# A change to a kernel

A Trainium2 kernel in Tile for eight cores. Each change is traced through the code before it is run; then its result is given, and at the end why.

## The inputs

From the reference program:

~~~python
D_MODEL = 1024
BATCH = 1
SEQ = 256
DEPTH = 1
HEAD_DIM = 64
RWKV_HEADS = 8
RWKV_WIDTH = RWKV_HEADS * HEAD_DIM
DECAY_LORA = 64
AAA_LORA = 64
GATE_LORA = 128
RWKV_PROJ_WIDTH = 3 * RWKV_WIDTH + DECAY_LORA + AAA_LORA + GATE_LORA
GN_EPS = 64e-5
MOBA_HEADS = 8
MOBA_WIDTH = MOBA_HEADS * HEAD_DIM
MOBA_BLOCK = 256
MOBA_TOP_K = 3
MOBA_Q_CHUNK = 64
IN_WIDTH = RWKV_PROJ_WIDTH + 3 * MOBA_WIDTH + 2 * D_MODEL
N_EXPERTS = 32
EXPERT_TOP_K = 4
D_FF = D_MODEL
SWIGLU_LIMIT = 7.0
SWIGLU_ALPHA = 1.702
RMS_EPS = 1e-5
GATE_NEG = -1e30
kernel_name = "hybrid_rwkv7_moba_moe_adaln_block"
_drawn_inputs = setup_float32
def setup_float32(seed: int = 0) -> dict:
    key = jax.random.key(0)
    ks = jax.random.split(key, 32)
    D, F, E = D_MODEL, D_FF, N_EXPERTS
    nrm = lambda k, shape, s: jax.random.normal(k, shape, jnp.float32) * s
    return {
        "x": nrm(ks[0], (BATCH, SEQ, D), 1.0),
        "c": nrm(ks[1], (BATCH, D), 1.0),
        "w_ada": nrm(ks[2], (D, 6 * D), D ** -0.5),
        "b_ada": nrm(ks[3], (6 * D,), 0.02),
        "norm1_g": 1.0 + nrm(ks[4], (D,), 0.02),
        "w_in": nrm(ks[5], (D, IN_WIDTH), D ** -0.5),
        "rwkv_mu": jax.random.uniform(ks[6], (RWKV_PROJ_WIDTH,), jnp.float32),
        "rwkv_w0": jax.random.uniform(ks[7], (RWKV_WIDTH,), jnp.float32, -6.0, -1.0),
        "rwkv_w2": nrm(ks[8], (DECAY_LORA, RWKV_WIDTH), 0.1 * DECAY_LORA ** -0.5),
        "rwkv_a0": nrm(ks[9], (RWKV_WIDTH,), 0.5),
        "rwkv_a2": nrm(ks[10], (AAA_LORA, RWKV_WIDTH), 0.1 * AAA_LORA ** -0.5),
        "rwkv_g2": nrm(ks[11], (GATE_LORA, RWKV_WIDTH), GATE_LORA ** -0.5),
        "rwkv_k_k": 0.85 + nrm(ks[12], (RWKV_WIDTH,), 0.02),
        "rwkv_k_a": 1.0 + nrm(ks[13], (RWKV_WIDTH,), 0.02),
        "rwkv_r_k": nrm(ks[14], (RWKV_HEADS, HEAD_DIM), 0.1),
        "rwkv_ln_w": 1.0 + nrm(ks[15], (RWKV_WIDTH,), 0.02),
        "rwkv_ln_b": nrm(ks[16], (RWKV_WIDTH,), 0.02),
        "w_branch_a": nrm(ks[17], (RWKV_WIDTH, D), RWKV_WIDTH ** -0.5),
        "w_branch_b": nrm(ks[18], (MOBA_WIDTH, D), MOBA_WIDTH ** -0.5),
        "w_out": nrm(ks[19], (D, D), D ** -0.5),
        "norm2_g": 1.0 + nrm(ks[20], (D,), 0.02),
        "router_w": nrm(ks[21], (D, E), D ** -0.5),
        "router_b": nrm(ks[22], (E,), 0.01),
        "exp_w_gate": nrm(ks[23], (E, D, F), D ** -0.5),
        "exp_b_gate": nrm(ks[24], (E, F), 0.02),
        "exp_w_up": nrm(ks[25], (E, D, F), D ** -0.5),
        "exp_b_up": nrm(ks[26], (E, F), 0.02),
        "exp_w_down": nrm(ks[27], (E, F, D), F ** -0.5),
        "exp_b_down": nrm(ks[28], (E, D), 0.02),
        "normf_g": 1.0 + nrm(ks[29], (D,), 0.02),
    }
def setup_float32(seed=0):
    import zlib
    import numpy as np
    out = dict(_drawn_inputs(seed))
    spreads = {}
    factors = {'rwkv_w2': 3.357,
     'rwkv_ln_w': 10.514,
     'rwkv_ln_b': 11.446,
     'router_b': 9.14,
     'exp_b_gate': 8.0,
     'exp_b_up': 21.741,
     'exp_b_down': 8.0,
     'normf_g': 26.751,
     'norm2_g': 4.015}
    for name, (base, spread) in spreads.items():
        noise = np.random.default_rng([zlib.crc32(name.encode()), seed]).standard_normal(out[name].shape)
        drawn = base * np.exp(spread * noise) if base else spread * noise
        out[name] = __import__('jax').numpy.asarray(drawn.astype(out[name].dtype))
    for name, factor in factors.items():
        out[name] = (out[name] * factor).astype(out[name].dtype)
    return out
def setup_inputs():
    return {k: jnp.asarray(v).astype(jnp.bfloat16) for k, v in setup_float32(0).items()}
~~~

## The kernel

This version passes the check below. Parts that the changes do not touch are left out, as marked.

~~~python
import math
from concourse import mybir
import concourse.bass as bass
AX = ("core_a", "core_b", "hbm")
BF = mybir.dt.bfloat16
F32 = mybir.dt.float32
OP = mybir.AluOpType
ACTF = mybir.ActivationFunctionType
AXL = mybir.AxisListType
CAP = 96
RING = 22
DEPTH = 3
GATE1, GATE2, GATE3 = 10, 13, 16
NEG = -1.0e30
RD = mybir.dt.float32r
FH = mybir.dt.float16
def input_shard_spec():
    return {
        "w_ada": (None, AX),
        "b_ada": (AX,),
        "rwkv_w0": (AX,),
        "rwkv_w2": (None, AX),
# ... lines 23 to 41 left out
def kernel(tc, ins, outs):
    nc = tc.nc
    out = outs[0]
    ENG = mybir.EngineType
    SYNC = mybir.DependencyInfo(mybir.DependencyClass.Sync, mybir.DependencyReason.DATA)
    V, S, G, T = nc.vector, nc.scalar, nc.gpsimd, nc.tensor
# ... lines 48 to 52 left out
    ):
        cnt = [0]
        cur = [ap_]
        def sb(shape, dt, name=None, pool=None):
            cnt[0] += 1
            return (pool or cur[0]).tile(shape, dt, name=name or f"t{cnt[0]}")
        def ps(shape=(128, 512), dt=F32):
            cnt[0] += 1
            return pp.tile(list(shape), dt, name=f"p{cnt[0]}", tag="bank")
# ... lines 62 to 72 left out
        ) as cc:
            def gather(i, dst, src):
                inc = cc.remote_dma_broadcast_einops(
                    dst[:], src[:], remote_sem=cc.sems[i], repeat="R p f -> S p R f"
                )
                cc.wait_inc(cc.sems[i], inc, acquire=[dst[:]])
# ... lines 79 to 85 left out
            def after(op, prev):
                tc.add_manual_dep(op.ins, prev.ins.name, SYNC, reason="order")
                return op
            def load(dst, src, eng=None):
                d = (eng or nc.sync).dma_start(out=dst, in_=src)
                if len(chain) >= DEPTH:
                    tc.add_manual_dep(d.ins, chain[-DEPTH].ins.name, SYNC, reason="pace")
                chain.append(d)
                return d
# ... lines 95 to 103 left out
            x_sb = sb([128, 2, 1024], BF, "x_sb", early)
# ... lines 105 to 117 left out
            wi = ins["w_in"].rearrange("(k p) f -> p k f", p=128)
            def load_w(dcol, scol, n):
                load(w_in[:, :, dcol : dcol + n], wi[:, :, scol])
            prb = sb([128, 10], BF, "prb", early)
# ... lines 122 to 144 left out
            for nm, e in order:
                src = ins[nm][e].rearrange("(k p) f -> p k f", p=128)
                for q in range(4):
                    t = rp.tile([128, 2, 1024], BF, name=f"w_{nm[4:]}_{e}_{q}", tag="wr")
                    wload.append(load(t[:], src[:, 2 * q : 2 * q + 2, :]))
                    wq[nm[4:], e, q] = t
            ones = sb([128, 128], BF, "ones", cp)
            G.memset(ones[:], 1.0)
            zero = sb([128, 128], BF, "zero", cp)
            G.memset(zero[:], 0.0)
            def tri(dst, src, op, base, cm, pat, fill=0.0):
                G.affine_select(
                    out=dst, in_=src, pattern=pat, compare_op=op, fill=fill, base=base,
                    channel_multiplier=cm,
                )
            ident = sb([128, 128], BF, "ident", cp)
            tri(ident[:], ones[:], OP.is_equal, 0, 1, [[-1, 128]])
            identh = sb([128, 128], FH, "identh", cp)
            V.tensor_copy(out=identh[:], in_=ident[:])
            identr = sb([128, 128], RD, "identr", cp)
            V.tensor_copy(out=identr[:], in_=ident[:])
            onesr = sb([128, 64], RD, "onesr", cp)
            V.tensor_copy(out=onesr[:], in_=ones[:, 0:64])
            m4 = sb([128, 4, 128], BF, "m4", cp)
            for j in (0, 2):
                tri(m4[:, j], ones[:], OP.is_gt, 0, -1, [[1, 128]])
                tri(m4[:, j + 1], ones[:], OP.is_ge, 0, -1, [[1, 128]])
            su = m4[:, 0]
            sl = sb([128, 128], BF, "sl", cp)
            tri(sl[:], ones[:], OP.is_gt, 0, 1, [[-1, 128]])
            def blockdiag(dst, src, b):
                nb = 128 // b
                d3 = dst.rearrange("p (n c) -> p n c", n=nb)
                s3 = src.rearrange("p (n c) -> p n c", n=nb)
                tri(d3, s3, OP.is_ge, 0, 1, [[-b, nb], [0, b]])
                tri(d3, d3, OP.is_ge, b - 1, -1, [[b, nb], [0, b]])
            mxn = sb([128, 2, 128], BF, "mxn", cp)
            blockdiag(mxn[:, 0], su, 16)
            blockdiag(mxn[:, 1], sl[:], 16)
            loff = sb([128, 128], BF, "loff", cp)
            G.tensor_tensor(out=loff[:], in0=sl[:], in1=mxn[:, 1], op=OP.subtract)
            negb = sb([128, 128], BF, "negb", cp)
            tri(negb[:], zero[:], OP.is_ge, 0, 1, [[-1, 128]], fill=NEG)
            negm = sb([128, 128], RD, "negm", cp)
            V.tensor_copy(out=negm[:], in_=negb[:])
            iot = sb([128, CAP], F32, "iot", cp)
            G.iota(iot[:], pattern=[[1, CAP]], base=0, channel_multiplier=0,
# ... lines 192 to 198 left out
            pw_ = ps()
            def warm(n, w=512, prev=None):
                for j in range(n):
                    op = T.matmul(pw_[:, 0:w], ident[:], m4[:].rearrange("p a t -> p (a t)")[:, 0:w], start=True, stop=True)
                    if prev is not None:
                        after(op, prev)
            pcr = ps((128, 8), BF)
            T.transpose(pcr[:], crow[:], ident[0:8, 0:8])
            c_sb = pcr[:]
            th0 = sb([128, 8], F32)
            th0_op = S.activation(out=th0[:], in_=c_sb, func=ACTF.Tanh, scale=0.5)
            sc2 = sb([128, 8], F32)
            V.scalar_tensor_tensor(out=sc2[:], in0=th0[:], scalar=1.0, in1=c_sb, op0=OP.add, op1=OP.mult)
# ... lines 212 to 216 left out
            for k in range(8):
                if k == 6:
                    ppr = ps((128, 32), BF)
                    T.transpose(ppr[:], prow[:], ident[0:32, 0:32])
                    par = sb([128, 32], F32, "par", ap_)
                    V.tensor_copy(out=par[:], in_=ppr[:])
                    n1g, b_ada, n2g = par[:, 8:16], par[:, 16:22], par[:, 22:30]
                for b in range(6):
                    T.matmul(
                        pm[:, 2 * b : 2 * b + 2], w_ada[:, k, b * 128 : (b + 1) * 128], scb[:, k],
                        start=(k == 0 and b == 0), stop=(k == 7), skip_group_check=True,
                    )
                if k in (1, 3):
                    warm(2)
            mod = sb([128, 6], F32)
            V.tensor_reduce(out=mod[:], in_=pm[:, 0:12].rearrange("p (b h) -> p b h", h=2), axis=AXL.X, op=OP.add)
            V.tensor_tensor(out=mod[:], in0=mod[:], in1=b_ada, op=OP.add)
            gather(0, mod_all, mod)
            def rstd_of(dst, ss, n, eps, eng=None):
                V.tensor_scalar(out=dst, in0=ss, scalar1=1.0 / n, scalar2=eps, op0=OP.mult, op1=OP.add)
                return G.tensor_tensor(out=dst, in0=dst, in1=nhalf[:, 0 : dst.shape[1]], op=OP.pow)
            ss1 = sb([128, 2], F32)
            junk = sb([128, 1024], BF, "junk", ap_)
            after(S.activation(out=junk[:], in_=x_sb[:, 0], func=ACTF.Square, accum_out=ss1[:, 0:1]), th0_op)
            junk2 = sb([128, 1024], BF)
            after(V.scalar_tensor_tensor(out=junk2[:], in0=x_sb[:, 1], scalar=1.0, in1=x_sb[:, 1], op0=OP.mult,
                                         op1=OP.mult, accum_out=ss1[:, 1:2]), scb_op)
            rs1 = sb([128, 2], F32)
            rs1_op = rstd_of(rs1[:], ss1[:], 1024.0, 1e-5)
            rkb = sb([64, 1], BF, "rkb", early)
            gsmall = lambda dst, src: after(nc.gpsimd.dma_start(out=dst, in_=src), rs1_op)
            lw = sb([128, 64], BF, "lw", early)
            gsmall(lw[0:64], ins["rwkv_w2"][:, :])
            gsmall(lw[64:128], ins["rwkv_a2"][:, :])
            g2w = sb([128, 64], BF, "g2w", early)
            gsmall(g2w[:], ins["rwkv_g2"][:, :])
            gsmall(rkb[:], ins["rwkv_r_k"].rearrange("a f -> f a"))
            lnw = sb([128, 64], BF, "lnw", early)
            lnb = sb([128, 64], BF, "lnb", early)
            gsmall(lnw[:], ins["rwkv_ln_w"][:].unsqueeze(0).broadcast_to([128, 64]))
            gsmall(lnb[:], ins["rwkv_ln_b"][:].unsqueeze(0).broadcast_to([128, 64]))
            rb = sb([1, 32], BF, "rb", ap_)
            gsmall(rb[:], ins["router_b"][:].unsqueeze(0))
            bgu = sb([64, 128], BF, "bgu", early)
            gsmall(bgu[0:32], ins["exp_b_gate"].rearrange("e (b p) -> (e b) p", p=128))
            gsmall(bgu[32:64], ins["exp_b_up"].rearrange("e (b p) -> (e b) p", p=128))
            gsmall(bdr[0:4], ins["exp_b_down"][:, :])
            nfg = sb([128, 128], BF, "nfg", ap_)
            gsmall(nfg[:], ins["normf_g"][:].unsqueeze(0).broadcast_to([128, 128]))
            dg1 = sb([128, 2, 128], FH)
            for i in range(2):
# ... lines 268 to 297 left out
            pop = {}
            def proj(j, prev=None):
                p = ps((128, 258))
                for k in range(8):
                    op = T.matmul(p[:], w_in[:, k, j * 128 : (j + 1) * 128], hT[:, k], start=(k == 0), stop=(k == 7))
                    if k == 0 and prev is not None:
                        after(op, prev)
                pop[j] = op
                return p
            def shift(p, j, dt=RD, prev=None):
                q = mid.tile([128, 256], F32, name="q", bufs=2)
                o = sb([128, 256], dt)
                q_op = S.activation(out=q[:], in_=p[:, 2:258], func=ACTF.Identity, scale=omu[:, j : j + 1])
                s_op = V.scalar_tensor_tensor(out=o[:], in0=p[:, 1:257], scalar=prm[:, j : j + 1], in1=q[:], op0=OP.mult,
                                              op1=OP.add)
                if prev is not None:
                    after(q_op, prev[0])
                    after(s_op, prev[1])
                return o
# ... lines 317 to 326 left out
            qA = mid.tile([128, 256], F32, name="q", bufs=2)
# ... lines 328 to 349 left out
            S.activation(out=km[:], in_=sa[:], func=ACTF.Identity, scale=hw[:, 2:3], bias=hw[:, 3:4])
            k2 = sb([64, 256], F32)
            G.tensor_tensor(out=k2[:], in0=km[:], in1=kf, op=OP.mult)
            c1 = -0.5 * math.exp(-0.5)
            Pe = sb([64, 2, 129], F32)
# ... lines 355 to 358 left out
            Pc = sb([64, 2, 129], F32)
            V.tensor_tensor(out=Pc[:], in0=Pe[:], in1=Pe[:, :, 64:65].broadcast_to([64, 2, 129]), op=OP.subtract)
            E1 = sb([64, 2, 129], F32)
            E2 = sb([64, 2, 129], F32)
            S.activation(out=E1[:], in_=Pc[:], func=ACTF.Exp, scale=c1)
            S.activation(out=E2[:], in_=Pc[:], func=ACTF.Exp, scale=-c1)
            dsc = sb([64, 1], F32)
            S.activation(out=dsc[:], in_=Pc[:, 0, 128:129], func=ACTF.Exp, scale=c1)
            E3 = sb([64, 129], F32)
            ex_op = S.activation(out=E3[:], in_=Pe[:, 1], func=ACTF.Exp, scale=c1)
            dgr = sb([128, 2, 128], RD)
            for c in range(2):
                V.tensor_scalar(out=dgr[:, c], in0=ident[:], scalar1=rnt[:, c : c + 1], scalar2=None, op0=OP.mult)
            rn = ps((64, 256))
            T.matmul(rn[:], onesr[:], dgr[:].rearrange("p c t -> p (c t)"), start=True, stop=True)
            kkn = sb([64, 256], F32)
            V.scalar_tensor_tensor(out=kkn[:], in0=kf, scalar=prm[0:64, 7:8], in1=rn[:], op0=OP.mult, op1=OP.mult)
            b2 = sb([64, 256], F32)
            V.scalar_tensor_tensor(out=b2[:], in0=sa[:], scalar=1.0, in1=kkn[:], op0=OP.add, op1=OP.mult)
            ASt = sb([64, 2, 128], FH)
            c2 = lambda t: t.rearrange("p (c t) -> p c t", c=2)
            AR = sb([64, 2, 2, 128], RD)
            bt = sb([64, 2, 128], RD)
            kt = sb([64, 2, 128], RD)
            V.scalar_tensor_tensor(out=AR[:, :, 0], in0=c2(kkn[:]), scalar=-1.0, in1=E1[:, :, 0:128], op0=OP.mult, op1=OP.mult)
            V.scalar_tensor_tensor(out=bt[:], in0=c2(b2[:]), scalar=0.5, in1=E2[:, :, 1:129], op0=OP.mult, op1=OP.mult)
            ar1_op = G.tensor_tensor(out=AR[:, :, 1], in0=c2(rf), in1=E1[:, :, 1:129], op=OP.mult)
            kt_op = V.tensor_tensor(out=kt[:], in0=c2(k2[:]), in1=E2[:, :, 1:129], op=OP.mult)
            pMs, pNs, X0, No, MT = [], [], [], [], []
            for c in range(2):
                pM = ps((128, 2, 256))
                arc = AR[:, c].rearrange("p a t -> p (a t)")
                pN = ps((128, 128))
                T.matmul(pM[:, 0], bt[:, c], arc, start=True, stop=True)
                T.matmul(pN[:], AR[:, c, 0], bt[:, c], start=True, stop=True)
                pMs.append(pM)
                pNs.append(pN)
            for c in range(2):
                pM_op = T.matmul(pMs[c][:, 1], kt[:, c], AR[:, c].rearrange("p a t -> p (a t)"), start=True, stop=True)
            for c in range(2):
                x0 = mid.tile([128, 3, 128], FH, name="xnl", bufs=4)
                V.tensor_tensor(out=x0[:, 0], in0=pMs[c][:, 0, 0:128], in1=mxn[:, 0], op=OP.mult)
                nx_op = V.tensor_tensor(out=x0[:, 1], in0=pNs[c][:], in1=mxn[:, 1], op=OP.mult)
                after(G.tensor_tensor(out=x0[:, 2], in0=x0[:, 0], in1=ident[:], op=OP.add), ar1_op)
                X0.append(x0)
            def evac(c, dst, src):
                if c == 0:
                    return V.tensor_copy(out=dst, in_=src)
                return S.activation(out=dst, in_=src, func=ACTF.Copy)
            mm = lambda o, l, r_: T.matmul(o, l, r_, start=True, stop=True)
            def mmacc(o, base, l, r_):
                T.matmul(o, ident[:], base, start=True, stop=False)
                T.matmul(o, l, r_, start=False, stop=True)
            eop = {}
            def rnd(fn, w, name):
                outs_ = []
                for c in range(2):
                    wc = w[c] if isinstance(w, tuple) else w
                    p = ps((128, wc))
                    fn(c, p)
                    o = mid.tile([128, 384], FH, name=name, bufs=4)
                    eop[len(eop)] = evac(c, o[:, 0:wc], p[:])
                    outs_.append(o)
                return outs_
            P0, P1, P2 = slice(0, 128), slice(128, 256), slice(256, 384)
            X0 = [x[:].rearrange("p a t -> p (a t)") for x in X0]
            def sq(A, c, p):
                mm(p[:, P0], A[c][:, P1], A[c][:, P0])
                return mm(p[:, P1], A[c][:, P0], A[c][:, P1])
            pes = []
            A1 = rnd(lambda c, p: pes.append(sq(X0, c, p)), 256, "xnl")
            a1_pe = pes[-1]
            for c in range(2):
                mt = sb([128, 3, 128], FH)
                mt_op = V.tensor_tensor(out=mt[:], in0=pMs[c][:].rearrange("p a (b t) -> p (a b) t", b=2)[:, 1:4],
                                        in1=m4[:, 1:4], op=OP.mult)
                MT.append(mt)
            after(mt_op, eop[0])
            rk = sb([64, 256], RD)
            rk_op = G.tensor_tensor(out=rk[:], in0=rf, in1=k2[:], op=OP.mult)
            after(rk_op, ar1_op)
            after(V.scalar_tensor_tensor(out=ASt[:, 0], in0=kkn[:, 128:256], scalar=-1.0, in1=E3[:, 0:128], op0=OP.mult,
                                         op1=OP.mult), nx_op)
            G.tensor_tensor(out=ASt[:, 1], in0=rf[:, 128:256], in1=E3[:, 1:129], op=OP.mult)
            vv = shift(pV, 2, FH, (ex_op, nx_op))
            xg = shift(pE, 4, F32, (ex_op, nx_op))
            pv = ps((128, 2, 128), FH)
            for c in range(2):
                after(T.transpose(pv[:, c], vv[:, c * 128 : (c + 1) * 128], identh[:]), pM_op)
            vt = sb([128, 2, 128], FH, "vt")
            S.activation(out=vt[:], in_=pv[:], func=ACTF.Copy)
            sg = sb([128, 256], F32)
            S.activation(out=sg[:], in_=xg[:], func=ACTF.Tanh, scale=0.5)
            sgb = sb([128, 256], FH)
            V.tensor_scalar(out=sgb[:], in0=sg[:], scalar1=0.5, scalar2=0.5, op0=OP.mult, op1=OP.add)
            rkw = sb([64, 2], RD)
            V.tensor_copy(out=rkw[:], in_=rkb[:].broadcast_to([64, 2]))
            pgb = ps((128, 2, 66))
            for c in range(2):
                pgb_op = T.matmul(pgb[:, c, 0:64], sgb[:, c * 128 : (c + 1) * 128], g2w[:], start=True, stop=True)
                T.matmul(pgb[:, c, 64:66], rk[:, c * 128 : (c + 1) * 128], rkw[:], start=True, stop=True)
            after(pgb_op, a1_pe)
            gbt = sb([128, 2, 66], F32)
            S.activation(out=gbt[:], in_=pgb[:], func=ACTF.Copy)
            vr = lambda c: vt[:, c, 0:64]
            lng = sb([128, 2, 64], F32)
            c2g = sb([128, 2, 64], F32)
            qT, kT = rr[64:128], kr[64:128]
            pS = ps((128, 384))
            T.matmul(pS[:, 0:128], qT[:, 0:128], kT[:, 0:128], start=True, stop=False)
            T.matmul(pS[:, 0:128], identr[:], negm[:], start=False, stop=True)
            T.matmul(pS[:, 128:384], qT[:, 128:256], kT[:], start=True, stop=False)
            T.matmul(pS[:, 256:384], identr[:], negm[:], start=False, stop=True)
            def lev2(c, p):
                mmacc(p[:, P2], X0[c][:, P2], A1[c][:, P1], X0[c][:, P2])
                sq(A1, c, p)
            A2 = rnd(lev2, 384, "xnl")
            for c in range(2):
                no = sb([128, 128], FH)
                after(V.tensor_tensor(out=no[:], in0=pNs[c][:], in1=loff[:], op=OP.mult), eop[2])
                No.append(no)
            def lev3(c, p):
                mmacc(p[:, P0], A2[c][:, P2], A2[c][:, P1], A2[c][:, P2])
                mm(p[:, P1], A2[c][:, P0], A2[c][:, P1])
            A3 = rnd(lev3, 256, "xnl")
            mx = sb([128, 2], F32)
            mx_ops = [V.reduce_max(out=mx[:, 0:1], in_=pS[:, 0:128], axis=AXL.X),
                      V.reduce_max(out=mx[:, 1:2], in_=pS[:, 128:384], axis=AXL.X)]
            nmx = sb([128, 2], F32)
            V.tensor_scalar(out=nmx[:], in0=mx[:], scalar1=-0.125, scalar2=None, op0=OP.mult)
            for op in mx_ops:
                after(op, eop[4])
            ex = sb([128, 384], F32)
            sm = sb([128, 2], F32)
            S.activation(out=ex[:, 0:128], in_=pS[:, 0:128], func=ACTF.Exp, scale=0.125, bias=nmx[:, 0:1], accum_out=sm[:, 0:1])
            S.activation(out=ex[:, 128:384], in_=pS[:, 128:384], func=ACTF.Exp, scale=0.125, bias=nmx[:, 1:2], accum_out=sm[:, 1:2])
            Dt = rnd(lambda c, p: mmacc(p[:], A3[c][:, P0], A3[c][:, P1], A3[c][:, P0]), 128, "xnl")
            rsm = sb([128, 2], F32)
            V.reciprocal(out=rsm[:], in_=sm[:])
            pr = sb([128, 384], FH)
            G.tensor_scalar(out=pr[:, 0:128], in0=ex[:, 0:128], scalar1=rsm[:, 0:1], scalar2=None, op0=OP.mult)
            G.tensor_scalar(out=pr[:, 128:384], in0=ex[:, 128:384], scalar1=rsm[:, 1:2], scalar2=None, op0=OP.mult)
            Z = []
            for c in range(2):
                pz = ps((128, 128))
                mm(pz[:, 0:64], MT[c][:, 1], vr(c))
                if c == 1:
                    mm(pz[:, 64:128], ASt[:, 0], ident[0:64, 0:64])
                z = sb([128, 128], FH)
                z_op = S.activation(out=z[:, 0 : 64 + 64 * c], in_=pz[:, 0 : 64 + 64 * c], func=ACTF.Copy)
                Z.append(z)
            U_op = z_op
            zw = (64, 128)
            ZW = (slice(256, 320), slice(256, 384))
            def lev5(c, p):
                mm(p[:, P0], No[c][:], Dt[c][:, P0])
                mm(p[:, P1], Dt[c][:, P0], No[c][:])
                mm(p[:, ZW[c]], Dt[c][:, P0], Z[c][:, 0 : zw[c]])
            B1 = rnd(lev5, (320, 384), "xnl")
            def lev6(c, p):
                mmacc(p[:, ZW[c]], B1[c][:, ZW[c]], B1[c][:, P0], B1[c][:, ZW[c]])
                sq(B1, c, p)
            B2 = rnd(lev6, (320, 384), "xnl")
            pP = ps((128, 3, 128), FH)
            for j in range(3):
                T.transpose(pP[:, j], pr[:, j * 128 : (j + 1) * 128], identh[:])
            pT = sb([128, 3, 128], FH)
            S.activation(out=pT[:], in_=pP[:], func=ACTF.Copy)
            VS = (slice(128, 192), slice(128, 256))
            def lev7(c, p):
                mmacc(p[:, VS[c]], B2[c][:, ZW[c]], B2[c][:, P0], B2[c][:, ZW[c]])
                mm(p[:, P0], B2[c][:, P1], B2[c][:, P0])
            B3 = rnd(lev7, (192, 256), "xnl")
            for c in range(2):
                l_op = V.tensor_tensor(out=lng[:, c], in0=gbt[:, c, 0:64], in1=lnw[:], op=OP.mult)
                after(l_op, eop[8])
                c_op = V.scalar_tensor_tensor(out=c2g[:, c], in0=vr(c), scalar=gbt[:, c, 64:65], in1=lnb[:],
                                       op0=OP.mult, op1=OP.add)
                after(c_op, eop[10])
                V.tensor_tensor(out=c2g[:, c], in0=c2g[:, c], in1=gbt[:, c, 0:64], op=OP.mult)
            xsl = sb([128, 2, 128], BF, "xsl", ap_)
            after(V.tensor_copy(out=xsl[:], in_=x_sb[:, :, bass.ds(vpid * 128, 128)]), U_op)
            pxt = ps((128, 2, 128), BF)
            for i in range(2):
                T.transpose(pxt[:, i], xsl[:, i], ident[:])
            xTs = sb([128, 256], BF, "xTs", ap_)
            S.activation(out=xTs[:], in_=pxt[:].rearrange("p i f -> p (i f)"), func=ACTF.Copy)
            pbt = ps((128, 64), BF)
            T.transpose(pbt[:], bgu[:], ident[0:64, 0:64])
            bT = sb([128, 64], F32, "bT", ap_)
            V.tensor_copy(out=bT[:, 0:32], in_=pbt[:, 0:32])
            V.tensor_scalar(out=bT[:, 32:64], in0=pbt[:, 32:64], scalar1=1.0, scalar2=None, op0=OP.add)
            pbk = ps((128, 2, 64))
            mm(pbk[:, 0], bt[:, 0], identr[0:64, 0:64])
            mm(pbk[:, 1], kt[:, 0], identr[0:64, 0:64])
            bkT = sb([128, 2, 64], BF)
            S.activation(out=bkT[:], in_=pbk[:], func=ACTF.Copy)
            U = rnd(lambda c, p: mmacc(p[:], B3[c][:, VS[c]], B3[c][:, P0], B3[c][:, VS[c]]), zw, "xnl")
            pst = ps((64, 64))
            T.matmul(pst[:], bkT[:, 1], vr(0), start=True, stop=False)
            T.matmul(pst[:], bkT[:, 0], U[0][:, 0:64], start=False, stop=True)
            st = sb([64, 64], FH)
            V.tensor_scalar(out=st[:], in0=pst[:], scalar1=dsc[:], scalar2=None, op0=OP.mult)
            pq = ps((64, 128))
            mm(pq[:], U[1][:, 64:128], MT[1][:, 0])
            qs = sb([64, 128], FH)
            V.tensor_tensor(out=qs[:], in0=pq[:], in1=ASt[:, 1], op=OP.add)
            pO = ps((128, 256))
            T.matmul(pO[64:128, 0:128], vt[:, 0, 64:128], pT[:, 0], start=True, stop=True)
            T.matmul(pO[64:128, 128:256], vt[:, 0, 64:128], pT[:, 1], start=True, stop=False)
            T.matmul(pO[64:128, 128:256], vt[:, 1, 64:128], pT[:, 2], start=False, stop=True)
            YP = sb([128, 256], FH, "YP")
            S.activation(out=YP[64:128], in_=pO[64:128], func=ACTF.Copy)
            pys, yns = [], []
            rv2 = sb([128, 2], F32)
            for c in range(2):
                py = ps((128, 64))
                T.matmul(py[:], MT[c][:, 2], vr(c), start=True, stop=False)
                T.matmul(py[:], MT[c][:, 0], U[c][:, 0:64], start=False, stop=(c == 0))
                if c == 1:
                    T.matmul(py[:], qs[:], st[:], start=False, stop=True)
                pys.append(py)
            for c in range(2):
                bs = sb([128, 6], F32)
                V.bn_stats(out=bs[:], in_=pys[c][:])
                ba = sb([128, 2], F32)
                V.bn_aggr(out=ba[:], in_=bs[:])
                V.tensor_scalar(out=rv2[:, c : c + 1], in0=ba[:, 1:2], scalar1=64e-5, scalar2=None, op0=OP.add)
                if c == 1:
                    G.tensor_tensor(out=rv2[:], in0=rv2[:], in1=nhalf[:], op=OP.pow)
                yn = sb([128, 64], F32)
                V.scalar_tensor_tensor(out=yn[:], in0=pys[c][:], scalar=ba[:, 0:1], in1=lng[:, c], op0=OP.subtract, op1=OP.mult)
                yns.append(yn)
            for c in range(2):
                ya = sb([128, 64], FH)
                V.scalar_tensor_tensor(out=ya[:], in0=yns[c][:], scalar=rv2[:, c : c + 1], in1=c2g[:, c], op0=OP.mult, op1=OP.add)
                pyt = ps((64, 128), FH)
                pyt_op = T.transpose(pyt[:], ya[:], identh[:])
                yp_op = V.tensor_copy(out=YP[0:64, c * 128 : (c + 1) * 128], in_=pyt[:])
            pF = proj(5, pyt_op)
            ta = sb([128, 256], F32, "ta", ap_)
            S.activation(out=ta[:], in_=pF[:, 2:258], func=ACTF.Tanh, scale=0.5)
            pG = proj(6, pyt_op)
            tb = sb([128, 256], F32, "tb", ap_)
            S.activation(out=tb[:], in_=pG[:, 2:258], func=ACTF.Tanh, scale=0.5)
            G2 = sb([128, 8], F32, "G2", ap_)
            V.scalar_tensor_tensor(out=G2[:], in0=mall[:, 32:40], scalar=1.0, in1=n2g, op0=OP.add, op1=OP.mult)
            sh2 = mall[:, 24:32]
            mb = sb([128, 24], FH, "mb", ap_)
            V.tensor_copy(out=mb[:], in_=mall[:, 24:48])
            own = sb([128, 2], F32, "own", ap_)
            V.tensor_scalar(out=own[:, 0:1], in0=mall[:, bass.ds(vpid + 16, 1)], scalar1=0.5, scalar2=None, op0=OP.mult)
            V.tensor_copy(out=own[:, 1:2], in_=G2[:, bass.ds(vpid, 1)])
            g1b = sb([128, 2], FH, "g1b", ap_)
            V.tensor_copy(out=g1b[:], in_=own[:])
            pg1 = ps((128, 2, 128))
            for j in range(2):
                pg1_op = T.matmul(pg1[:, j], g1b[:, j : j + 1].broadcast_to([128, 128]), ident[:], start=True, stop=True)
            after(pg1_op, pyt_op)
            gg = sb([128, 2, 128], F32, "gg", ap_)
            S.activation(out=gg[:], in_=pg1[:], func=ACTF.Copy)
            g1bc, g2c = gg[:, 0], gg[:, 1]
            g2bc = sb([128, 1024], F32, "g2bc", ap_)
# ... lines 622 to 715 left out
            gs0 = rot.tile([128, 2, CAP], BF, name="gs")
# ... lines 717 to 737 left out
            for e in range(4):
                gs = gs0 if e == 0 else rot.tile([128, 2, CAP], BF, name="gs")
# ... lines 740 to 742 left out
                hs = rot.tile([128, 8, CAP], BF, name="hs")
# ... lines 744 to 751 left out
                gt = rot.tile([128, 8, CAP], BF, name="gt")
                th = rot.tile([128, 8, CAP], BF, name="th")
                uu = rot.tile([128, 8, CAP], BF, name="uu")
# ... lines 755 to 777 left out
                g2s = rot.tile([128, 2, CAP], BF, name="g2s")
# ... lines 779 to 798 left out
            for e in range(4):
# ... lines 800 to 805 left out
                for h in range(2):
                    ysl = rot.tile([CAP, 512], BF, name=f"ysl{h}")
# ... lines 808 to 847 left out
~~~

## The check

Each version is built for the chip and then run in the instruction-level simulator with its race detector on. The run must end, and the outputs must be finite and agree with the reference within bounds. A version can fail by a data race, a semaphore race, a deadlock, NaN or inf, wrong values, a read of memory that it has not written, or a refusal by the build. The simulator fills memory that was never written with NaN and refuses most reads of bytes that still belong to an earlier tile. Tile gives a tile its slot at its first write; tiles of one tag take their slots in the order in which the code first writes them, while other ready work may be reordered; a deadlock over slots is found when the kernel is built.

## Change 1, to the kernel above

~~~diff
--- before.py
+++ after.py
@@ -163,6 +163,8 @@
             V.tensor_copy(out=identh[:], in_=ident[:])
             identr = sb([128, 128], RD, "identr", cp)
             V.tensor_copy(out=identr[:], in_=ident[:])
+            nid = sb([64, 64], BF, "nid", cp)
+            V.tensor_scalar(out=nid[:], in0=ident[0:64, 0:64], scalar1=-1.0, scalar2=None, op0=OP.mult)
             onesr = sb([128, 64], RD, "onesr", cp)
             V.tensor_copy(out=onesr[:], in_=ones[:, 0:64])
             m4 = sb([128, 4, 128], BF, "m4", cp)
@@ -226,11 +228,11 @@
                         pm[:, 2 * b : 2 * b + 2], w_ada[:, k, b * 128 : (b + 1) * 128], scb[:, k],
                         start=(k == 0 and b == 0), stop=(k == 7), skip_group_check=True,
                     )
-                if k in (1, 3):
-                    warm(2)
+                if k in (1, 3, 5, 7):
+                    warm(2 if k < 7 else 4)
             mod = sb([128, 6], F32)
             V.tensor_reduce(out=mod[:], in_=pm[:, 0:12].rearrange("p (b h) -> p b h", h=2), axis=AXL.X, op=OP.add)
-            V.tensor_tensor(out=mod[:], in0=mod[:], in1=b_ada, op=OP.add)
+            mod_op = V.tensor_tensor(out=mod[:], in0=mod[:], in1=b_ada, op=OP.add)
             gather(0, mod_all, mod)
             def rstd_of(dst, ss, n, eps, eng=None):
                 V.tensor_scalar(out=dst, in0=ss, scalar1=1.0 / n, scalar2=eps, op0=OP.mult, op1=OP.add)
@@ -242,7 +244,7 @@
             after(V.scalar_tensor_tensor(out=junk2[:], in0=x_sb[:, 1], scalar=1.0, in1=x_sb[:, 1], op0=OP.mult,
                                          op1=OP.mult, accum_out=ss1[:, 1:2]), scb_op)
             rs1 = sb([128, 2], F32)
-            rs1_op = rstd_of(rs1[:], ss1[:], 1024.0, 1e-5)
+            rs1_op = after(rstd_of(rs1[:], ss1[:], 1024.0, 1e-5), mod_op)
             rkb = sb([64, 1], BF, "rkb", early)
             gsmall = lambda dst, src: after(nc.gpsimd.dma_start(out=dst, in_=src), rs1_op)
             lw = sb([128, 64], BF, "lw", early)
@@ -370,7 +372,7 @@
             for c in range(2):
                 V.tensor_scalar(out=dgr[:, c], in0=ident[:], scalar1=rnt[:, c : c + 1], scalar2=None, op0=OP.mult)
             rn = ps((64, 256))
-            T.matmul(rn[:], onesr[:], dgr[:].rearrange("p c t -> p (c t)"), start=True, stop=True)
+            rn_op = T.matmul(rn[:], onesr[:], dgr[:].rearrange("p c t -> p (c t)"), start=True, stop=True)
             kkn = sb([64, 256], F32)
             V.scalar_tensor_tensor(out=kkn[:], in0=kf, scalar=prm[0:64, 7:8], in1=rn[:], op0=OP.mult, op1=OP.mult)
             b2 = sb([64, 256], F32)
@@ -384,6 +386,14 @@
             V.scalar_tensor_tensor(out=bt[:], in0=c2(b2[:]), scalar=0.5, in1=E2[:, :, 1:129], op0=OP.mult, op1=OP.mult)
             ar1_op = G.tensor_tensor(out=AR[:, :, 1], in0=c2(rf), in1=E1[:, :, 1:129], op=OP.mult)
             kt_op = V.tensor_tensor(out=kt[:], in0=c2(k2[:]), in1=E2[:, :, 1:129], op=OP.mult)
+            qT, kT = rr[64:128], kr[64:128]
+            pS = ps((128, 384))
+            ps_op = T.matmul(pS[:, 0:128], qT[:, 0:128], kT[:, 0:128], start=True, stop=False)
+            T.matmul(pS[:, 0:128], identr[:], negm[:], start=False, stop=True)
+            after(ps_op, rn_op)
+            ps_op = T.matmul(pS[:, 128:384], qT[:, 128:256], kT[:], start=True, stop=False)
+            T.matmul(pS[:, 256:384], identr[:], negm[:], start=False, stop=True)
+            after(ps_op, rn_op)
             pMs, pNs, X0, No, MT = [], [], [], [], []
             for c in range(2):
                 pM = ps((128, 2, 256))
@@ -401,6 +411,12 @@
                 nx_op = V.tensor_tensor(out=x0[:, 1], in0=pNs[c][:], in1=mxn[:, 1], op=OP.mult)
                 after(G.tensor_tensor(out=x0[:, 2], in0=x0[:, 0], in1=ident[:], op=OP.add), ar1_op)
                 X0.append(x0)
+            for c in range(2):
+                nf = sb([128, 128], F32)
+                S.activation(out=nf[:], in_=pNs[c][:], func=ACTF.Copy)
+                no = sb([128, 128], FH)
+                G.tensor_tensor(out=no[:], in0=nf[:], in1=loff[:], op=OP.mult)
+                No.append(no)
             def evac(c, dst, src):
                 if c == 0:
                     return V.tensor_copy(out=dst, in_=src)
@@ -428,71 +444,51 @@
             pes = []
             A1 = rnd(lambda c, p: pes.append(sq(X0, c, p)), 256, "xnl")
             a1_pe = pes[-1]
-            for c in range(2):
-                mt = sb([128, 3, 128], FH)
-                mt_op = V.tensor_tensor(out=mt[:], in0=pMs[c][:].rearrange("p a (b t) -> p (a b) t", b=2)[:, 1:4],
-                                        in1=m4[:, 1:4], op=OP.mult)
-                MT.append(mt)
-            after(mt_op, eop[0])
             rk = sb([64, 256], RD)
             rk_op = G.tensor_tensor(out=rk[:], in0=rf, in1=k2[:], op=OP.mult)
             after(rk_op, ar1_op)
-            after(V.scalar_tensor_tensor(out=ASt[:, 0], in0=kkn[:, 128:256], scalar=-1.0, in1=E3[:, 0:128], op0=OP.mult,
-                                         op1=OP.mult), nx_op)
+            G.tensor_tensor(out=ASt[:, 0], in0=kkn[:, 128:256], in1=E3[:, 0:128], op=OP.mult)
             G.tensor_tensor(out=ASt[:, 1], in0=rf[:, 128:256], in1=E3[:, 1:129], op=OP.mult)
-            vv = shift(pV, 2, FH, (ex_op, nx_op))
-            xg = shift(pE, 4, F32, (ex_op, nx_op))
+            vv = shift(pV, 2, FH, (ex_op, eop[0]))
             pv = ps((128, 2, 128), FH)
             for c in range(2):
-                after(T.transpose(pv[:, c], vv[:, c * 128 : (c + 1) * 128], identh[:]), pM_op)
+                after(T.transpose(pv[:, c], vv[:, c * 128 : (c + 1) * 128], identh[:]), a1_pe)
             vt = sb([128, 2, 128], FH, "vt")
             S.activation(out=vt[:], in_=pv[:], func=ACTF.Copy)
-            sg = sb([128, 256], F32)
-            S.activation(out=sg[:], in_=xg[:], func=ACTF.Tanh, scale=0.5)
-            sgb = sb([128, 256], FH)
-            V.tensor_scalar(out=sgb[:], in0=sg[:], scalar1=0.5, scalar2=0.5, op0=OP.mult, op1=OP.add)
-            rkw = sb([64, 2], RD)
-            V.tensor_copy(out=rkw[:], in_=rkb[:].broadcast_to([64, 2]))
-            pgb = ps((128, 2, 66))
-            for c in range(2):
-                pgb_op = T.matmul(pgb[:, c, 0:64], sgb[:, c * 128 : (c + 1) * 128], g2w[:], start=True, stop=True)
-                T.matmul(pgb[:, c, 64:66], rk[:, c * 128 : (c + 1) * 128], rkw[:], start=True, stop=True)
-            after(pgb_op, a1_pe)
-            gbt = sb([128, 2, 66], F32)
-            S.activation(out=gbt[:], in_=pgb[:], func=ACTF.Copy)
             vr = lambda c: vt[:, c, 0:64]
             lng = sb([128, 2, 64], F32)
             c2g = sb([128, 2, 64], F32)
-            qT, kT = rr[64:128], kr[64:128]
-            pS = ps((128, 384))
-            T.matmul(pS[:, 0:128], qT[:, 0:128], kT[:, 0:128], start=True, stop=False)
-            T.matmul(pS[:, 0:128], identr[:], negm[:], start=False, stop=True)
-            T.matmul(pS[:, 128:384], qT[:, 128:256], kT[:], start=True, stop=False)
-            T.matmul(pS[:, 256:384], identr[:], negm[:], start=False, stop=True)
+            pbk = ps((128, 2, 64))
+            after(mm(pbk[:, 0], bt[:, 0], identr[0:64, 0:64]), a1_pe)
+            mm(pbk[:, 1], kt[:, 0], identr[0:64, 0:64])
+            bkT = sb([128, 2, 64], BF)
+            S.activation(out=bkT[:], in_=pbk[:], func=ACTF.Copy)
             def lev2(c, p):
                 mmacc(p[:, P2], X0[c][:, P2], A1[c][:, P1], X0[c][:, P2])
                 sq(A1, c, p)
             A2 = rnd(lev2, 384, "xnl")
-            for c in range(2):
-                no = sb([128, 128], FH)
-                after(V.tensor_tensor(out=no[:], in0=pNs[c][:], in1=loff[:], op=OP.mult), eop[2])
-                No.append(no)
             def lev3(c, p):
                 mmacc(p[:, P0], A2[c][:, P2], A2[c][:, P1], A2[c][:, P2])
                 mm(p[:, P1], A2[c][:, P0], A2[c][:, P1])
             A3 = rnd(lev3, 256, "xnl")
+            for c in range(2):
+                mt = sb([128, 3, 128], FH)
+                mt_op = V.tensor_tensor(out=mt[:], in0=pMs[c][:].rearrange("p a (b t) -> p (a b) t", b=2)[:, 1:4],
+                                        in1=m4[:, 1:4], op=OP.mult)
+                after(mt_op, eop[2 + 2 * c])
+                MT.append(mt)
+            Dt = rnd(lambda c, p: mmacc(p[:], A3[c][:, P0], A3[c][:, P1], A3[c][:, P0]), 128, "xnl")
             mx = sb([128, 2], F32)
             mx_ops = [V.reduce_max(out=mx[:, 0:1], in_=pS[:, 0:128], axis=AXL.X),
                       V.reduce_max(out=mx[:, 1:2], in_=pS[:, 128:384], axis=AXL.X)]
             nmx = sb([128, 2], F32)
             V.tensor_scalar(out=nmx[:], in0=mx[:], scalar1=-0.125, scalar2=None, op0=OP.mult)
             for op in mx_ops:
-                after(op, eop[4])
+                after(op, eop[6])
             ex = sb([128, 384], F32)
             sm = sb([128, 2], F32)
             S.activation(out=ex[:, 0:128], in_=pS[:, 0:128], func=ACTF.Exp, scale=0.125, bias=nmx[:, 0:1], accum_out=sm[:, 0:1])
             S.activation(out=ex[:, 128:384], in_=pS[:, 128:384], func=ACTF.Exp, scale=0.125, bias=nmx[:, 1:2], accum_out=sm[:, 1:2])
-            Dt = rnd(lambda c, p: mmacc(p[:], A3[c][:, P0], A3[c][:, P1], A3[c][:, P0]), 128, "xnl")
             rsm = sb([128, 2], F32)
             V.reciprocal(out=rsm[:], in_=sm[:])
             pr = sb([128, 384], FH)
@@ -503,7 +499,7 @@
                 pz = ps((128, 128))
                 mm(pz[:, 0:64], MT[c][:, 1], vr(c))
                 if c == 1:
-                    mm(pz[:, 64:128], ASt[:, 0], ident[0:64, 0:64])
+                    mm(pz[:, 64:128], ASt[:, 0], nid[:])
                 z = sb([128, 128], FH)
                 z_op = S.activation(out=z[:, 0 : 64 + 64 * c], in_=pz[:, 0 : 64 + 64 * c], func=ACTF.Copy)
                 Z.append(z)
@@ -525,34 +521,30 @@
             pT = sb([128, 3, 128], FH)
             S.activation(out=pT[:], in_=pP[:], func=ACTF.Copy)
             VS = (slice(128, 192), slice(128, 256))
+            l7_pe = []
             def lev7(c, p):
                 mmacc(p[:, VS[c]], B2[c][:, ZW[c]], B2[c][:, P0], B2[c][:, ZW[c]])
-                mm(p[:, P0], B2[c][:, P1], B2[c][:, P0])
+                l7_pe.append(mm(p[:, P0], B2[c][:, P1], B2[c][:, P0]))
             B3 = rnd(lev7, (192, 256), "xnl")
-            for c in range(2):
-                l_op = V.tensor_tensor(out=lng[:, c], in0=gbt[:, c, 0:64], in1=lnw[:], op=OP.mult)
-                after(l_op, eop[8])
-                c_op = V.scalar_tensor_tensor(out=c2g[:, c], in0=vr(c), scalar=gbt[:, c, 64:65], in1=lnb[:],
-                                       op0=OP.mult, op1=OP.add)
-                after(c_op, eop[10])
-                V.tensor_tensor(out=c2g[:, c], in0=c2g[:, c], in1=gbt[:, c, 0:64], op=OP.mult)
-            xsl = sb([128, 2, 128], BF, "xsl", ap_)
-            after(V.tensor_copy(out=xsl[:], in_=x_sb[:, :, bass.ds(vpid * 128, 128)]), U_op)
-            pxt = ps((128, 2, 128), BF)
-            for i in range(2):
-                T.transpose(pxt[:, i], xsl[:, i], ident[:])
-            xTs = sb([128, 256], BF, "xTs", ap_)
-            S.activation(out=xTs[:], in_=pxt[:].rearrange("p i f -> p (i f)"), func=ACTF.Copy)
-            pbt = ps((128, 64), BF)
-            T.transpose(pbt[:], bgu[:], ident[0:64, 0:64])
-            bT = sb([128, 64], F32, "bT", ap_)
-            V.tensor_copy(out=bT[:, 0:32], in_=pbt[:, 0:32])
-            V.tensor_scalar(out=bT[:, 32:64], in0=pbt[:, 32:64], scalar1=1.0, scalar2=None, op0=OP.add)
-            pbk = ps((128, 2, 64))
-            mm(pbk[:, 0], bt[:, 0], identr[0:64, 0:64])
-            mm(pbk[:, 1], kt[:, 0], identr[0:64, 0:64])
-            bkT = sb([128, 2, 64], BF)
-            S.activation(out=bkT[:], in_=pbk[:], func=ACTF.Copy)
+            xg = shift(pE, 4, F32, (ex_op, eop[8]))
+            sg = sb([128, 256], F32)
+            S.activation(out=sg[:], in_=xg[:], func=ACTF.Tanh, scale=0.5)
+            sgb = sb([128, 256], FH)
+            G.tensor_scalar(out=sgb[:], in0=sg[:], scalar1=0.5, scalar2=0.5, op0=OP.mult, op1=OP.add)
+            rkw = sb([64, 2], RD)
+            G.tensor_copy(out=rkw[:], in_=rkb[:].broadcast_to([64, 2]))
+            pgb = ps((128, 2, 66))
+            for c in range(2):
+                pgb_op = T.matmul(pgb[:, c, 0:64], sgb[:, c * 128 : (c + 1) * 128], g2w[:], start=True, stop=True)
+                after(pgb_op, l7_pe[-1])
+                T.matmul(pgb[:, c, 64:66], rk[:, c * 128 : (c + 1) * 128], rkw[:], start=True, stop=True)
+            gbt = sb([128, 2, 66], F32)
+            S.activation(out=gbt[:], in_=pgb[:], func=ACTF.Copy)
+            for c in range(2):
+                l_op = G.tensor_tensor(out=lng[:, c], in0=gbt[:, c, 0:64], in1=lnw[:], op=OP.mult)
+                G.tensor_scalar(out=c2g[:, c], in0=vr(c), scalar1=gbt[:, c, 64:65], scalar2=None, op0=OP.mult)
+                G.tensor_tensor(out=c2g[:, c], in0=c2g[:, c], in1=lnb[:], op=OP.add)
+                G.tensor_tensor(out=c2g[:, c], in0=c2g[:, c], in1=gbt[:, c, 0:64], op=OP.mult)
             U = rnd(lambda c, p: mmacc(p[:], B3[c][:, VS[c]], B3[c][:, P0], B3[c][:, VS[c]]), zw, "xnl")
             pst = ps((64, 64))
             T.matmul(pst[:], bkT[:, 1], vr(0), start=True, stop=False)
@@ -576,8 +568,9 @@
                 T.matmul(py[:], MT[c][:, 2], vr(c), start=True, stop=False)
                 T.matmul(py[:], MT[c][:, 0], U[c][:, 0:64], start=False, stop=(c == 0))
                 if c == 1:
-                    T.matmul(py[:], qs[:], st[:], start=False, stop=True)
+                    py_op = T.matmul(py[:], qs[:], st[:], start=False, stop=True)
                 pys.append(py)
+            pF = proj(5, py_op)
             for c in range(2):
                 bs = sb([128, 6], F32)
                 V.bn_stats(out=bs[:], in_=pys[c][:])
@@ -595,7 +588,18 @@
                 pyt = ps((64, 128), FH)
                 pyt_op = T.transpose(pyt[:], ya[:], identh[:])
                 yp_op = V.tensor_copy(out=YP[0:64, c * 128 : (c + 1) * 128], in_=pyt[:])
-            pF = proj(5, pyt_op)
+            xsl = sb([128, 2, 128], BF, "xsl", ap_)
+            after(V.tensor_copy(out=xsl[:], in_=x_sb[:, :, bass.ds(vpid * 128, 128)]), U_op)
+            pxt = ps((128, 2, 128), BF)
+            for i in range(2):
+                after(T.transpose(pxt[:, i], xsl[:, i], ident[:]), pyt_op)
+            xTs = sb([128, 256], BF, "xTs", ap_)
+            S.activation(out=xTs[:], in_=pxt[:].rearrange("p i f -> p (i f)"), func=ACTF.Copy)
+            pbt = ps((128, 64), BF)
+            after(T.transpose(pbt[:], bgu[:], ident[0:64, 0:64]), pyt_op)
+            bT = sb([128, 64], F32, "bT", ap_)
+            V.tensor_copy(out=bT[:, 0:32], in_=pbt[:, 0:32])
+            V.tensor_scalar(out=bT[:, 32:64], in0=pbt[:, 32:64], scalar1=1.0, scalar2=None, op0=OP.add)
             ta = sb([128, 256], F32, "ta", ap_)
             S.activation(out=ta[:], in_=pF[:, 2:258], func=ACTF.Tanh, scale=0.5)
             pG = proj(6, pyt_op)
~~~

### Trace

1. Hunks in diff order.
   - `nid`: new [64,64] BF tile in `cp`, minus identity.
   - Warm-ups at k = 5 and 7 write `pw_` again.
   - `mod_op` is named, and `rs1_op` waits on it.
   - `rn_op` is named. `pS` (tag "bank") is written before `pM`/`pN`.
   - `nf` copies `pNs` to SBUF, and `no` is formed on G.
   - `mt` moves after A3. `ASt[:, 0]` loses its sign and moves to G. `vv` and `pv` get later edges. `pbk`/`bkT` move up. `mx`/`ex` move behind `Dt`.
   - `pz` uses `nid`.
   - `xg`, `sgb`, `rkw`, `pgb`, `gbt` move after B3, where `lng` and `c2g` were already written, with G work.
   - `pF` moves before `bn_stats`. `xsl`, `pxt`, `pbt`, `bT` move after `pyt`.

2. Warm-up. Over k = 0..7 the calls fall at k = 1, 3, 5 with two matmuls and at k = 7 with four. Each writes `pw_[:, 0:512]`, 2048 bytes, one bank, `start=True`. Operands are `ident` and `m4`, written earlier by G. `pw_` is never read in the printed lines. `pm` is a different tile, so the `start` clears no `pm` bits. Closed.

3. Does `after(rstd_of(...), mod_op)` make a cycle? `mod_op` needs `pm` (`w_ada`, `scb`) and `b_ada`, a slice of `par` from `prow`. None of these is a `gsmall` load: those load `lw`, `g2w`, `rkb`, `lnw`, `lnb`, `rb`, `bgu`, `bdr`, `nfg`. `ss1` depends on `x_sb`, `th0_op` and `scb_op`. `mod_op` does not depend on `rs1`, and `gather(0, ...)` reads only `mod`. `after` returns its op, so `rs1_op` stays usable by `gsmall`. No cycle.

4. Early `pS`: are the operands written? `rr` and `kr` come from left-out lines, all of which lie before the new place. `identr` and `negm` are constants. Group one writes columns 0:128 with `start=True`, then the mask closes it; group two starts at 128:384 only after that in code order. The second start clears the bank's bits, but the Trainium skill says data is kept, and nothing adds to 0:128 afterwards. The mask then adds onto 256:384, whose bits group two set. Matmuls complete in program order on TensorE by the same skill page (TensorE: Matmul & The Clock Gate). The order within the bank is as needed provided queue order is kept, which the same-bank tracking gives.

5. Can bank slots deadlock? The pool size is left out; a bank per tile allows at most 8. `pV` and `pE` are live, then `rn` 3, `pS` 4, `pM0` 5, `pN0` 6, `pM1` 7, `pN1` 8. `rn` frees after `kkn`, which `bt` needs before any `pM` write, so seven remain.
   - A1 c=0 takes the eighth. A1 c=1 needs a release: `pN0` is freed by `nx_op` and the `nf` copy, neither of which waits on A1.
   - Were `pw_` also live, `pN1` would take `rn`'s slot and A1 would take the `pN` slots, which still free themselves.
   - `pV` frees through `vv`, which waits on `eop[0]`, A1's first evacuation. `pv` waits on `a1_pe`. Both lie behind A1 only.
   - In A2 and A3, `pE`, `pS`, `pM0`, `pM1` stay held, leaving at least three slots, and the rounds recycle through evacuation.

6. Do the long holds of `pM`, `pS`, `pE` close on themselves? `eop` numbering: A1 0,1; A2 2,3; A3 4,5; Dt 6,7; B1 8,9; B2 10,11; B3 12,13.
   - `mt` c=0 waits `eop[2]` and c=1 waits `eop[4]`; both exist already at that line.
   - `mx` waits `eop[6]`, and Dt is now written above it, so no missing key.
   - `xg` waits `eop[8]`, while `pgb` waits `l7_pe[-1]`, appended for c = 0 and 1, and `mm` returns its op. `U` follows `pgb` in tag order, but `pgb` needs nothing from `U`. No cycle.

7. Rotating `mid` tiles. "xnl" has four slots, first written in the order X0, A1, A2, A3, Dt, B1, B2, B3, U, two tiles each. A2 c=0 replaces X0[0], whose last readers are `lev2(0)`'s matmuls feeding that evacuation. The moved code reads no "xnl" tile, so later trips such as B2 over Dt also hold. "q" gives `vv` and then `xg` a slot each, and each old `q` is consumed by its own `s_op`.

8. The sign. `ASt[:, 0]` was −kkn·E3 and is now +kkn·E3. Its only printed reader is `mm(pz[:, 64:128], ASt[:, 0], nid[:])`: a [64,128] stationary and [64,64] moving operand give [128,64], multiplied by −I. The product is the same. `ASt[:, 1]`, read by `qs`, is untouched. `nid` is written by V as −1·`ident` before use. The fp16/bf16 mix is that of the `ident` form.

9. G operands: does any lie in PSUM, which G cannot reach?
   - `no` reads `nf` and `loff`, both SBUF; `nf` is filled by S from `pNs[c]`.
   - `ASt` reads `kkn` and `E3`. `sgb` reads `sg`; `rkw` reads `rkb`.
   - `lng` and `c2g` read `gbt`, `lnw`, `lnb` and `vt`, all SBUF.
   - The fused multiply-add becomes a `tensor_scalar` with an F32 [128,1] pointer, then an add, then the multiply by the gate: (v·s + b)·g, as before. `No` is still the product with `loff` before fp16 rounding.
   - `rkw` is written as RD by G, from a [64,1] source broadcast to two. All pass through tiles, whose dependencies Tile tracks.

10. PSUM sharing. `nf` on S and `nx_op` on V both read `pNs[c]`. The Trainium skill says even two reads of one bank collide. Both name one tile, and Tile serializes a same-bank pair of two engines within a tensor. `pS` is read by V and then by S through `nmx`. Closed.

11. Moved consumers. `bkT` is written before `pst`; `lng` and `c2g` before the `yn` and `ya` reads; `MT` before Z; `No` before `lev5`. `pF = proj(5, py_op)` has `py_op` set on c = 1; its 258 fp32 columns are 1032 bytes, one bank, and its live neighbours include `pys` and short-lived tiles. `xTs` and `bT` have no reader between the old and new places. `x_sb` and `bgu` are read later, but no printed line ends `early` before then.

12. Space: `nid` adds 128 bytes and two `nf` add 1024 per partition before padding. Growth is small and the total cannot be formed.

13. Weighing: no fault was followed to a failure. The riskiest new access is the S copy of `pNs[c]` into `nf` while `pS` holds a bank from before `pM`. It is closed by `nf` depending only on `pN`, which frees the bank for A1. The remaining doubt is space and the unseen bank count. The forecast is a pass.

Verdict before the run: it passes the check (chance of passing: 87 in 100).

### Result

The version passed the check.

## Why change 1 passed

A near version produced NaN or inf:

~~~text
concourse.bass_interp.WorkerFailure: Worker process crashed during simulation: 1 (exit code 1), 2 (exit code 1), 3 (exit code 1), 4 (exit code 1), 5 (exit code 1), 6 (exit code 1), 7 (exit code 1), 8 (exit code 1)
Worker 1 raised bass_rust.NonfiniteError: t106_597 has 362 nonfinite elements, 2.20947265625%
(The other workers' errors are in this exception's `raised`, and on stderr.)
~~~

From that version to this one:

~~~diff
--- before.py
+++ after.py
@@ -413,5 +413,5 @@
                 X0.append(x0)
             for c in range(2):
-                nf = sb([128, 128], FH)
+                nf = sb([128, 128], F32)
                 S.activation(out=nf[:], in_=pNs[c][:], func=ACTF.Copy)
                 no = sb([128, 128], FH)
~~~

The place most easily broken is the new staging copy of `pNs[c]` into `nf`. `pN` is the full [128,128] product of `AR[:, c, 0]` and `bt[:, c]`. Those carry `E1` (exponent `c1`) and `E2` (exponent `-c1`), so entries that the mask later removes can be very large. The removed code let V read fp32 PSUM, multiply by `loff` and only then write fp16 `no`. G cannot read PSUM, so this version needs an unmasked copy, and `nf = sb([128, 128], F32)` keeps those entries finite until `loff` zeroes them.

The near version differs only in `FH` there. Its message gives 362 elements as 2.20947265625%, hence 16384 = 128 × 128, the shape of `nf`. Other unnamed tiles also hold 16384 elements, but only the dtype of `nf` differs, and all that is computed before `nf` is the same as in the version that passed, so `nf` is the first tile that can turn nonfinite: entries beyond fp16's largest finite value, 65504, become inf when S writes them. Masking afterwards would not help, since inf times 0 is NaN.

The deciding rule is number range, applied to the dtypes in the code: mask before narrowing, or stage in a type that holds the unmasked values. The actual size of the entries depends on `Pe`, whose filling is left out; the near run's nonfinite elements are the evidence. No chip run of either version is shown.

The trace in hindsight. The forecast was right. Step 9 holds the deciding fact in one clause, "`No` is still the product with `loff` before fp16 rounding", but it never asks how large the unmasked entries of `nf` are, nor what an fp16 copy would do. Step 13 instead ranks the same copy as risky for its bank, so the real risk was closed only in passing. Step 5 assumes at most 8 banks because the pool size is left out; step 12 forms no total. The pass settles, for this build and simulator, the doubts over bank slots and space. Steps 3 and 4 rest partly on left-out lines that load `prow` and write `rr` and `kr`.

To carry over. When a masked product is moved off PSUM through a staging copy, check that the staging dtype holds the values the mask has not yet removed; here fp16 does not and fp32 does.
